# A change to a kernel

A Trainium2 kernel in Tile. Each change is traced through the code before it is run; then its result is given, and at the end why.

## The inputs

From the reference program:

~~~python
D_MODEL = 1024
BATCH = 1
SEQ = 2048
DEPTH = 1
DEC_BATCH = 8
DEC_SEQ = 8
PAST_LEN = 4096
PAGE_SIZE = 128
D_MIX = D_MODEL
HD_A = 64
H_A = (D_MIX // 2) // HD_A
D_A = H_A * HD_A
H_B = 4
DV_B = (D_MIX - D_A) // H_B
DK_B = DV_B // 2
D_B = H_B * DV_B
GATE_RANK = 16
GATE_TAU = 16.0
GLA_CHUNK = 64
DILATED = ((128, 1), (512, 4), (2048, 16))
MAX_WINDOW = 2048
BAND_BLOCK = 128
ROPE_THETA = 10000.0
EPS = 1e-6
SPLIT_SIZES = (D_A, D_A, D_A, H_B * DK_B, H_B * DK_B, D_B, GATE_RANK, D_A, D_B)
D_IN = sum(SPLIT_SIZES)
kernel_name = 'hymba_dilated_swa_gla_step'
_drawn_inputs = setup_inputs
def setup_inputs(seed: int = 0) -> dict:
    key = jax.random.key(seed)
    ks = jax.random.split(key, 13)
    win = min(MAX_WINDOW, PAST_LEN)
    nrm = lambda kk, shape, scale: scale * jax.random.normal(kk, shape, dtype=jnp.float32)
    return {
        'x_prompt': nrm(ks[0], (BATCH, SEQ, D_MODEL), 1.0),
        'x_sample': nrm(ks[1], (DEC_BATCH, DEC_SEQ, D_MODEL), 1.0),
        'cache_k_win': nrm(ks[2], (DEPTH, DEC_BATCH, win, H_A, HD_A), 1.0),
        'cache_v_win': nrm(ks[3], (DEPTH, DEC_BATCH, win, H_A, HD_A), 1.0),
        'state_gla': nrm(ks[4], (DEPTH, DEC_BATCH, H_B, DK_B, DV_B), 1.0),
        'norm_w': 1.0 + nrm(ks[5], (DEPTH, D_MODEL), 0.02),
        'w_in': nrm(ks[6], (DEPTH, D_MODEL, D_IN), D_MODEL ** -0.5),
        'w_gate_up': nrm(ks[7], (DEPTH, GATE_RANK, H_B * DK_B), GATE_RANK ** -0.5),
        'b_gate': nrm(ks[8], (DEPTH, H_B * DK_B), 0.1),
        'q_norm_w': 1.0 + nrm(ks[9], (DEPTH, HD_A), 0.02),
        'k_norm_w': 1.0 + nrm(ks[10], (DEPTH, HD_A), 0.02),
        'gla_norm_w': 1.0 + nrm(ks[11], (DEPTH, DV_B), 0.02),
        'w_out': nrm(ks[12], (DEPTH, D_MIX, D_MODEL), D_MIX ** -0.5),
    }
def setup_inputs(seed=0):
    import zlib
    import numpy as np
    out = dict(_drawn_inputs(seed))
    spreads = {}
    factors = {'q_norm_w': 62.511, 'gla_norm_w': 18.548}
    for name, (base, spread) in spreads.items():
        noise = np.random.default_rng([zlib.crc32(name.encode()), seed]).standard_normal(out[name].shape)
        drawn = base * np.exp(spread * noise) if base else spread * noise
        out[name] = __import__('jax').numpy.asarray(drawn.astype(out[name].dtype))
    for name, factor in factors.items():
        out[name] = (out[name] * factor).astype(out[name].dtype)
    return out
~~~

## The kernel

This version passes the check below. Parts that the changes do not touch are left out, as marked.

~~~python
from contextlib import ExitStack
import concourse.bass as bass
import concourse.tile as tile
from concourse import mybir
from concourse._compat import with_exitstack
F32 = mybir.dt.float32
F32R = mybir.dt.float32r
F16 = mybir.dt.float16
BF16 = mybir.dt.bfloat16
I32 = mybir.dt.int32
AF = mybir.ActivationFunctionType
ALU = mybir.AluOpType
AX = mybir.AxisListType
PSUM = bass.MemoryType.PSUM
DRAM = bass.MemoryType.DRAM
P = 128
D = 1024
# ... lines 18 to 43 left out
def tile_hymba(ctx: ExitStack, tc: tile.TileContext, A: dict):
# ... lines 45 to 47 left out
    dram = ctx.enter_context(tc.tile_pool(name="dram", bufs=1, space=DRAM))
# ... lines 49 to 79 left out
    cp = ctx.enter_context(tc.tile_pool(name="const", bufs=1))
# ... lines 81 to 95 left out
    def rsqrt(pool, out, ss, scale, n, w, tag, factor=1.0, eng=None):
# ... lines 97 to 99 left out
        (eng or DVE).tensor_scalar(v[:n], ss, scale, EPS, ALU.mult, ALU.add)
# ... lines 101 to 104 left out
        if w == 1:
            DVE.tensor_scalar(a[:n], r[:n], r[:n], half, ALU.mult, ALU.mult)
            DVE.tensor_scalar(a[:n], a[:n], v[:n], 1.5, ALU.mult, ALU.add)
            DVE.tensor_scalar(out, a[:n], r[:n], None, ALU.mult)
            return
        if eng is not None:
            eng.tensor_tensor(a[:n], r[:n], r[:n], ALU.mult)
            eng.tensor_tensor(a[:n], a[:n], v[:n], ALU.mult)
            eng.tensor_scalar(a[:n], a[:n], half, 1.5, ALU.mult, ALU.add)
# ... lines 114 to 117 left out
        DVE.scalar_tensor_tensor(out, a[:n], 1.5, r[:n], ALU.add, ALU.mult)
    class gla_core:
# ... lines 120 to 134 left out
        def turn(self):
# ... lines 136 to 140 left out
            DVE.tensor_reduce(
                dd[:C], prod[:C].rearrange("p c (h d) -> p (c h) d", d=64), AX.X, ALU.add
# ... lines 143 to 173 left out
        def decay(self):
# ... lines 175 to 190 left out
            for p in range(2):
                DVE.tensor_tensor_scan(
                    b[:, p, :], self.scan_m[:, :n], la[:, p, :], 0.0, ALU.mult, ALU.add
# ... lines 194 to 196 left out
        def front(self, li):
# ... lines 198 to 201 left out
            D = gt.tile([P, 2 * n], F32, name=f"D_{self.tagp}_{B}", tag="D", bufs=2)
# ... lines 203 to 309 left out
    WAIT = object()
    def weave(*parts, until=()):
        until = list(until or parts)
        parts = list(parts)
        for p in parts:
            p.append(0)
        while any(any(q is p for p in parts) for q in until):
            for p in sorted(parts, key=lambda p: (p[2] + 0.5) / p[1]):
                r = next(p[0], parts)
                if r is not WAIT:
                    break
            p[2] += 1
            if r is parts:
                parts = [q for q in parts if q is not p]
        return [[g, n - done] for g, n, done in parts]
    ck, cv = (A[n_][0].rearrange("b w h d -> b w (h d)") for n_ in ("cache_k_win", "cache_v_win"))
    W = S
    with ExitStack() as c1:
        ps_Y, ps_S, ps_P, ps_O = (
            c1.enter_context(tc.tile_pool(name=f"ps_{n}", bufs=2, space=PSUM)) for n in "YSPO"
        )
        kp = c1.enter_context(tc.tile_pool(name="p1c", bufs=1))
        sm = c1.enter_context(tc.tile_pool(name="sm", bufs=2))
        wp = c1.enter_context(tc.tile_pool(name="wp", bufs=3))
        c_in, c_dot, c_first, c_att, c_b3 = (ExitStack() for _ in range(5))
        def right(stack, name, bufs):
            return stack.enter_context(
                tc.tile_pool(name=name, bufs=bufs, side="right", reuse_waits="tile")
            )
        wr = right(c_in, "wr", 4)
        zp = right(c_in, "zp", 2)
        hp = right(c_in, "hp", 4)
        hps = right(c_in, "hps", 1)
        sk = right(c_dot, "sk", 2)
        xp = right(c_first, "xp", 2)
        at1 = c_att.enter_context(tc.tile_pool(name="at1", bufs=1))
        sp = c_att.enter_context(tc.tile_pool(name="sp", bufs=3))
        ptp = c_att.enter_context(tc.tile_pool(name="ptp", bufs=3))
        op = c_att.enter_context(tc.tile_pool(name="op", bufs=7))
        ap_ = c_att.enter_context(tc.tile_pool(name="ap", bufs=2))
        vp = c_att.enter_context(tc.tile_pool(name="vp", bufs=11))
# ... lines 351 to 367 left out
        def attend(tag, nh, nb, scores, mask, vf, nmf, denf, OT, pre=None, post=None, neg=-1.0):
            w = nb * P
            t = {}
            def qk():
# ... lines 372 to 382 left out
                for i in range(nh):
                    sl = slice(i * w, (i + 1) * w)
                    DVE.tensor_tensor_reduce(
                        s[:, sl], s_ps[:, sl], mask, neg, BIG, ALU.add, ALU.min, nmf(i)
# ... lines 387 to 416 left out
        def added(out, O):
# ... lines 418 to 421 left out
            DVE.tensor_tensor(out, o4[:, :, 0], l[:], ALU.add)
        xs, early = {}, []
        early_ht = ap_.tile([P, 4, 2, D], F16, name="early_ht", tag="kk", bufs=1)
        def fetch(t):
            n = NS if t == "s" else P
            if t in (0, 1, 2, 3):
                if t % 2 == 0:
                    early.append(ap_.tile([P, 2, D], F32, name=f"x_{t}", tag="qq"))
# ... lines 430 to 504 left out
        def load_w(name, between=(), behind=()):
# ... lines 506 to 511 left out
            for k in range(KT):
# ... lines 513 to 516 left out
                raws.append(raw)
                if k == KT // 2 - 1:
                    for f in between:
                        fetch(f)
            for f in behind:
                fetch(f)
# ... lines 523 to 573 left out
        def qk_take(nm_, i, g, z, inv, n, t, row0):
# ... lines 575 to 584 left out
            DVE.tensor_reduce(
                ss[:n, i * NH : (i + 1) * NH], sq[:n].rearrange("p (h d) -> p h d", h=NH),
                AX.X, ALU.add,
            )
            return i == g - 1
        def qk_post(names, n, t):
# ... lines 591 to 616 left out
            DVE.tensor_tensor(t1[:n, :g], t1[:n, :g], t2[:n, :g], ALU.add)
# ... lines 618 to 624 left out
        def post(name, z, inv, n, t):
            done.add((name, t))
# ... lines 627 to 687 left out
        def sample_sum(acc, w, hs, c0, ncol):
# ... lines 689 to 696 left out
            DVE.tensor_tensor(a[:, :ncol], a[:, :ncol], acc[:NS, :ncol], ALU.add)
# ... lines 698 to 714 left out
        def unit(m, pp, br, x):
# ... lines 716 to 757 left out
            for a in range(2):
# ... lines 759 to 770 left out
                out.append(attend(
# ... lines 772 to 828 left out
        sk_state = {"pool": sk}
        def dot(out, kt, qt, tag):
            sk = sk_state["pool"]
# ... lines 832 to 834 left out
        def sum_of(out, pr):
            DVE.tensor_reduce(
                out, pr[:].rearrange("p (u k d) -> p u k d", u=2, k=4), AX.X, ALU.add
# ... lines 838 to 840 left out
        def sample_keys(b, t):
            sk = sk_state["pool"]
            qt = sk_state["q", t] = sk.tile([P, 512], F32, name=f"qb_{b}_{t}", tag="qbc")
            SP.dma_start(qt[:], q_s[8 * b + t : 8 * b + t + 1, :].to_broadcast([P, 512]))
            k3 = sk_state["k3", t] = sk.tile([P, 512], F32, name=f"k3_{b}_{t}", tag="k3")
            SP.dma_start(k3[:], ck[b].rearrange("(m r) c -> r m c", r=16)[t])
            if t < 4:
                k2 = sk_state["k2", t] = sk.tile([P, 512], F32, name=f"k2_{b}_{t}", tag="k2")
                SP.dma_start(k2[:], ck[b, W - 512 : W, :].rearrange("(j r) c -> r j c", r=4)[t])
        def sample_scores(b, t):
            if t == 0:
                sk_state["sc"] = sk_state["pool"].tile(
                    [P, 2, 64], F32, name=f"sck_{b}", tag="sc"
                )
            sc = sk_state["sc"]
            out = sc[:].rearrange("p g (u t k) -> p g t u k", u=2, t=8)[:, :, t]
            qt = sk_state["q", t]
            dot(out[:, 1], sk_state["k3", t][:], qt[:], f"3_{b}_{t}")
            dot(out[:, 0], sk_state["k2", t % 4][:], qt[:], f"2_{b}_{t}")
            if t == 7:
                keep_scores(b, sc)
        def scores_of(batches):
            todo = [(b, t) for b in batches for t in (0, 4, 1, 5, 2, 6, 3, 7)]
            def step(i):
                if i < len(todo):
                    sample_keys(*todo[i])
                if i:
                    sample_scores(*todo[i - 1])
            return [lambda i=i: step(i) for i in range(len(todo) + 1)]
# ... lines 870 to 873 left out
        fetch("s")
# ... lines 875 to 920 left out
        work, side = deque(), deque()
        def pipeline():
# ... lines 923 to 927 left out
            while True:
                item = work.popleft() if work else None
                if item is None and stage == [None] * 3:
# ... lines 931 to 943 left out
        def pump():
            return next(pipe) is not False
        ahead = {}
        def project(name, tiles):
            w, inv = loaded[name]
            _, ncol = BLOCKS[name]
            halves = [(name, 0, ncol)] if name != "g" else [("g0", 0, 272), ("g1", 272, 256)]
            for t in tiles:
                if (name, t) in ahead:
                    reload(ahead[name, t])
                n = NS if t == "s" else P
                for part, o0, nc_ in halves:
                    acc = ps_Y.tile([P, 512], F32, name=f"acc_{part}_{t}", tag="Y")
                    if t == "s":
                        z = sample_sum(acc, w, hT[t], o0, nc_)
                        yield
                    else:
                        hi, lo = hT[t]
                        z = acc[:, :nc_]
                        cols = slice(o0, o0 + nc_)
                        for k in range(KT):
                            for i, (a_, p_) in enumerate(((hi, 0), (hi, 1), (lo, 0))):
                                PE.matmul(
                                    z, a_[:, k, :], w[:, p_, k, cols],
                                    start=(k == 0 and i == 0), stop=(k == KT - 1 and i == 2),
                                )
                            if k < KT - 1:
                                yield
                    post(part, z, inv, n, t)
                    yield
        def steps(name):
            return (2 if name == "g" else 1) * (NT * KT + 2)
        credit = rate = 0.0
        def dot_next():
            if side:
                side.popleft()()
        def first(m):
            tiles = list(range(4 * m, 4 * m + 4))
            if m == 0:
                for name in "vqk":
                    for t in (["s"] if name == "v" else []) + tiles:
                        yield from project(name, [t])
                        if name == "v":
                            if t == 0:
                                at_once(load_w("q"))
                            elif t == 3:
                                at_once(load_w("k", (), [4, 5, 6]))
                        elif name == "k":
                            fetch(t + 7)
                            prep(t + 4)
                return
            for t in tiles:
                for name in "vqk":
                    if (name, t) == ("q", 15):
                        at_once(load_w("qkb"))
                    yield from project(name, [t])
                    dot_next()
                if t < 9:
                    fetch(t + 7)
                if t < 12:
                    prep(t + 4)
            if m == 1:
                for name in "qk":
                    yield from project(name, ["s"])
        for m in range(4):
            for _ in first(m):
                credit += 3 * rate
                while credit >= 1:
                    credit -= 1
                    pump()
            queries(m, 0)
            for pp in range(2):
                for br in (1, 2):
                    for x in range(4):
# ... lines 1018 to 1024 stand in the diff
        uses = [(n_, t) for n_ in order for t in order[n_]]
        ahead.update((u, uses[i + 3][1]) for i, u in enumerate(uses[:-3]) if i)
        b3 = right(c_b3, "b3", 2)
        for r in range(16):
            work.extend(branch3(r))
        def attention():
            while pump():
                yield
        def rest(*names):
            for t in ["s"] + order[names[0]]:
                for name in names:
                    yield from project(name, [t])
        def dots():
            while side:
                side.popleft()()
                yield
        att = [attention(), 5.2 * len(work)]
        host = [rest("qkb"), steps("qkb")]
        weave(host, att, [chain(load_w("g"), load_w("vb")), 4 * KT], [dots(), len(side) + 3])
        c_b3.close()
        c_dot.close()
        c_att.close()
        c_gla = ExitStack()
        gst, gl, gt, gc = (
            c_gla.enter_context(tc.tile_pool(name=n_, bufs=b_, reuse_waits="tile"))
            for n_, b_ in (("gst", 1), ("gl", 2), ("gt", 1), ("gc", 1))
        )
        gpools = (gl, gt, ps_O, ps_S, ps_P)
        masks = gc.tile([P, len(LEVELS), 32], F32, name="gmask")
        scan_m = gc.tile([P, 256], F32, name="scan_m")
        wgu = gc.tile([17, 256], F32, name="wgu")
        def gla_tables():
            SP.dma_start(wgu[:16, :], A["w_gate_up"][0])
            SP.dma_start(wgu[16:17, :], A["b_gate"])
            SP.dma_start(scan_m[:], A["c_scan"])
            for r0 in (0, 64):
                SP.dma_start(
                    masks[r0 : r0 + 64], A["c_gmask"][r0 : r0 + 64, :, r0 // 2 : r0 // 2 + 32]
                )
        Sbd = []
        st = {"wgu": wgu, "E": [], "ks": [], "qbd": []}
        for lst, nm_, shape, m, eng in (
            (st["E"], "E", [P, 3, 256], 2, DVE), (st["ks"], "ks", [P, 512], 3, DVE),
            (st["qbd"], "qbd", [P, 2, 256], 3, DVE), (Sbd, "Sbd", [P, 2, 256], 2, POOL),
        ):
            for i in range(m):
                t = gst.tile(shape, F32, name=f"{nm_}{i}")
                eng.memset(t[:], 0.0)
                lst.append(t)
        full = gst.tile([P, 8, P], F32, name="full")
        POOL.memset(full[:], 0.0)
        mixed = set()
        ob_ss = kp.tile([P, 4 * (NT + 1)], F32, name="ob_ss")
        POOL.memset(ob_ss[:], 1.0)
        def at_heads(t):
            c = 0 if t == "s" else 4 * (t + 1)
            return ob_ss[:, c : c + 4]
        def chunk(core, gc):
            c, r0 = gc % 2, gc * P
            ebv = core.eb[:].rearrange("p a (c s) -> p a c s", s=P)
            vb = vbs.pop(gc)
            old, new = Sbd[gc % 2], Sbd[(gc + 1) % 2]
            U = ps_O.tile([P, 512], F32, name=f"U_{gc}", tag="O")
            for h in range(4):
                p, j = divmod(h, 2)
                PE.matmul(
                    U[64 * j : 64 * j + 64, p * P : (p + 1) * P],
                    core.kdt[:, c, 64 * h : 64 * h + 64], vb[:, h * P : (h + 1) * P],
                    start=True, stop=True,
                )
            O = ps_O.tile([P, 512], F32, name=f"O_{gc}", tag="O")
            for p in range(2):
                if gc:
                    PE.matmul(
                        O[:, p * 256 : (p + 1) * 256], core.qe[:, p, c * P : (c + 1) * P],
                        old[:, p, :], start=True, stop=False,
                    )
                for j in range(2):
                    h = 2 * p + j
                    PE.matmul(
                        O[:, h * P : (h + 1) * P], full[:, c * 4 + h, :],
                        vb[:, h * P : (h + 1) * P], start=(gc == 0), stop=(gc == 0 or j == 1),
                    )
            for p in range(2):
                for j in range(2):
                    sl = slice(64 * j, 64 * j + 64)
                    DVE.scalar_tensor_tensor(
                        new[sl, p, j * P : (j + 1) * P], old[sl, p, j * P : (j + 1) * P],
                        ebv[sl, p, c, P - 1 : P],
                        U[sl, p * P : (p + 1) * P], ALU.mult, ALU.add,
                    )
            gla_out(gt, O, P, r0, f"c{gc}", at_heads(gc))
            mixed.add(gc)
        vbs = {}
        def fetch_vb(gc):
            vb = vbs[gc] = gl.tile([P, 512], F32, name=f"vb_{gc}", tag="vb")
            SP.dma_start(vb[:], vb_d[gc * P : (gc + 1) * P, :])
        def upto(name, t):
            while (name, t) not in done:
                yield WAIT
        def gla_prompt():
            NE, NL = S // 256, len(LEVELS)
            cores = [
                gla_core(gpools, st, 256 * e, 256, P, LEVELS, scan_m, masks, f"e{e}", full)
                for e in range(NE)
            ]
            cores[0].load()
# ... lines 1132 to 1137 stand in the diff
            cores[0].decay()
            yield
            for e in range(NE + 1):
                core = cores[e] if e < NE else None
                last = cores[e - 1] if e else None
                nxt = cores[e + 1] if e + 1 < NE else None
                for s in range(NL + 2):
                    if core and s < NL:
                        core.front(s)
                    if last and s == 0:
                        last.turned()
                        for c in range(2):
                            yield from upto("vb", 2 * e - 2 + c)
                            fetch_vb(2 * e - 2 + c)
                    if core and s >= 2:
                        core.back(s - 2)
                    if last and s in (1, 2):
                        chunk(last, 2 * e - 3 + s)
                    if not core:
                        if s == 2:
                            return
                        yield
                        continue
                    if s == 3 and nxt:
                        yield from upto("g0", 2 * e + 3)
                        nxt.load()
                        nxt.load_gates()
                    if s == 5 and nxt:
                        nxt.turn()
                    if s == 6 and nxt:
                        nxt.decay()
                    if s == 7:
                        core.queries()
                        core.decayed(P)
                    if s == 8:
# ... lines 1173 to 1180 stand in the diff
            SP.dma_start(scn[:], A["c_scan_s"])
            bm = g1.tile([NS, 8], F32, name="bm")
# ... lines 1183 to 1188 stand in the diff
            DVE.memset(own[:], 0.0)
            E, ks, qbd = (
                own[:, 0:192].rearrange("p (i c) -> p i c", i=3), own[:, 192:320],
                own[:, 320:448].rearrange("p (i c) -> p i c", i=2),
            )
            own = {"wgu": wgu, "E": [E] * 2, "ks": [ks] * 3, "qbd": [qbd] * 3}
            core = gla_core(
                gpools, own, S, NS, NS, LEVELS[:3], scn, masks, "smp", keep=(g1, 1)
            )
            core.load()
            core.load_gates()
            core.turn()
            yield
            core.decay()
            yield
            for li in range(3):
                core.front(li)
                yield
                core.back(li)
            core.queries()
            core.decayed(8)
            core.turned()
            yield
            qe, eb, kdt, Am = core.qe, core.eb, core.kdt, core.Ac
            s0 = A["state_gla"][0]
            so = A["state_gla_sample"][0]
            ebv = eb[:].rearrange("p a (b t) -> p a b t", t=8)
            for p in range(2):
                qxs = g1.tile([P, 8, 72], F32, name=f"qxs_{p}", tag="qxs")
                POOL.memset(qxs[:], 0.0)
                POOL.tensor_copy(
                    qxs[:, :, 0:8], qe[:, p, :].rearrange("p (b t) -> p b t", t=8)
                )
                S0 = g1.tile([P, 8, 256], F32, name=f"S0_{p}", tag="S0")
                POOL.memset(S0[:], 0.0)
                for j in range(2):
                    SP.dma_start(
                        S0[64 * j : 64 * j + 64, :, j * P : (j + 1) * P],
                        s0[:, 2 * p + j].rearrange("b k v -> k b v"),
                    )
                yield
                qxp = qxs[:].rearrange("p b s -> p (b s)")
                O = ps_O.tile([P, 512], F32, name=f"O_s{p}", tag="O")
                for bt in range(8):
                    PE.matmul(
                        O[:NS, 0:256], qxp[:, 64 * bt : 64 * bt + 64],
                        S0[:, bt, :], start=(bt == 0), stop=False,
                    )
                for j in range(2):
                    h = 2 * p + j
                    PE.matmul(
                        O[:NS, j * P : (j + 1) * P], Am[:NS, h, :],
                        vb[:, h * P : (h + 1) * P], start=False, stop=(j == 1),
                    )
                ob = g1.tile([NS, 256], F32, name=f"ob_s{p}", tag="ob")
                ACT.activation(ob[:], O[:NS, 0:256], AF.Copy)
                SP.dma_start(ob_d[S : S + NS, p * 256 : (p + 1) * 256], ob[:])
                for j in range(2):
                    h = 2 * p + j
                    jk = gt.tile([P, P], BF16, name=f"obq_s{h}", tag="obq", bufs=2)
                    ACT.activation(
                        jk[:NS], ob[:, j * P : (j + 1) * P], AF.Square,
                        accum_out=at_heads("s")[:NS, h : h + 1],
                    )
                yield
                for j in range(2):
                    h = 2 * p + j
                    js = slice(64 * j, 64 * j + 64)
                    sd = S0[js, :, j * P : (j + 1) * P]
                    for q in range(2):
                        sq = sd[:, 4 * q : 4 * q + 4, :]
                        vx = g1.tile([NS, 4, P], F32, name=f"vx_{h}_{q}", tag="vx")
                        POOL.tensor_tensor(
                            vx[:],
                            vb[:, h * P : (h + 1) * P].unsqueeze(1).to_broadcast([NS, 4, P]),
                            bm[:, 4 * q : 4 * q + 4].unsqueeze(2).to_broadcast([NS, 4, P]),
                            ALU.mult,
                        )
                        POOL.tensor_tensor(
                            sq, sq,
                            ebv[js, p, 4 * q : 4 * q + 4, 7:8].to_broadcast([64, 4, P]), ALU.mult
                        )
                        U = ps_O.tile([P, 512], F32, name=f"U_s{h}{q}", tag="O")
                        PE.matmul(
                            U[js], kdt[:NS, 0, 64 * h : 64 * h + 64], vx[:], start=True, stop=True
                        )
                        DVE.tensor_tensor(
                            sq, sq, U[js].rearrange("p (b v) -> p b v", b=4), ALU.add
                        )
# ... lines 1278 to 1293 stand in the diff
                    yield WAIT
                with ExitStack() as order:
                    for p_ in st["pins"]:
                        order.enter_context(tc.issue_after(p_))
                    for out, pr in sums:
                        sum_of(out, pr)
                    if i > 1 and todo[i - 2][1] == 7:
                        keep_scores(todo[i - 2][0], scs.pop(0))
                    if i < len(todo):
                        sample_keys(*todo[i])
                    sums = []
                    if 0 < i <= len(todo):
                        b, t = todo[i - 1]
                        if t == 0:
                            scs.append(sk_state["pool"].tile(
                                [P, 2, 64], F32, name=f"sck_{b}", tag="sc"
                            ))
                        out = scs[-1][:].rearrange("p g (u t k) -> p g t u k", u=2, t=8)[:, :, t]
                        for g, k_ in ((1, sk_state["k3", t]), (0, sk_state["k2", t % 4])):
                            pr = sk_state["pool"].tile(
                                [P, 512], F32, name=f"pr{g}_{b}_{t}", tag="pr", bufs=4
                            )
                            POOL.tensor_tensor(pr[:], k_[:], sk_state["q", t][:], ALU.mult)
# ... lines 1317 to 1339 stand in the diff
            SP.dma_start(
                A["state_gla_prompt"][0, 0, h], fin[64 * j : 64 * j + 64, p, j * P : (j + 1) * P]
            )
        c_gla.close()
        cb = c1.enter_context(tc.tile_pool(name="cb", bufs=2, reuse_waits="tile"))
        cb1 = c1.enter_context(tc.tile_pool(name="cb1", bufs=1, reuse_waits="tile"))
        place = lambda t: slice(0, 1) if t == "s" else slice(t + 1, t + 2)
        p2, smx, smxa = (cb1.tile([P, NT + 1], F32, name=n_) for n_ in ("p2", "smx", "smxa"))
        va = cb1.tile([P, 2], F32, name="va")
        for i, c_ in enumerate((2048.0 / M_SCALE, 1.0 / (P_SCALE * W_SCALE * H_SCALE * V_SCALE))):
            DVE.tensor_scalar(va[:, i : i + 1], powers["v"][:], c_, None, ALU.mult)
        ob_rs = cb1.tile([P, 4 * (NT + 1)], F32, name="ob_rs")
        rsqrt(cb1, ob_rs[:], ob_ss[:], 1.0 / 128.0, P, 4 * (NT + 1), "ob")
        def scales(c):
            DVE.tensor_scalar(p2[:, c], gmax["a"][:, c], va[:, 0:1], None, ALU.mult)
            DVE.tensor_scalar(
                p2[:, c], gmax["b"][:, c], 11.4 / M_SCALE, p2[:, c], ALU.mult, ALU.max
            )
            power(p2[:, c], p2[:, c])
            DVE.reciprocal(smx[:, c], p2[:, c])
            DVE.tensor_scalar(smxa[:, c], smx[:, c], va[:, 1:2], None, ALU.mult)
        def gates(t, n, rows):
            pool, tag = (cb1, "zs") if t == "s" else (cb, "z")
            z = pool.tile([P, 2, 512], F32, name=f"zl_{t}", tag=tag)
            for i, src in enumerate((ga_d, gb_d)):
                SP.dma_start(z[:n, i], src[rows, :])
            DVE.tensor_scalar(z[:n], z[:n], -80.0, None, ALU.max)
            a = cb1.tile([P, 2, 512], F32, name=f"sa_{t}", tag="sa")
            ACT.activation(a[:n], z[:n], AF.Exp, scale=-1.0)
            ACT.activation(a[:n], a[:n], AF.Ln, bias=ones[:n])
            ACT.activation(a[:n], a[:n], AF.Exp, scale=-1.0)
            for i, n_ in enumerate("ab"):
                DVE.tensor_tensor_reduce(
                    z[:n, i], z[:n, i], a[:n, i], 1.0, 0.28, ALU.mult, ALU.max,
                    gmax[n_][:n, place(t)],
                )
            scales(place(t))
            return z[:, 0], z[:, 1]
        def normed(t, n, rows):
            pool, tag = (cb1, "obs") if t == "s" else (cb, "ob")
            ob = pool.tile([P, 512], F32, name=f"obl_{t}", tag=tag)
            SP.dma_start(ob[:n], ob_d[rows, :])
            c = 0 if t == "s" else 4 * (t + 1)
            for h in range(4):
                s = slice(h * P, (h + 1) * P)
                ACT.activation(ob[:n, s], ob[:n, s], AF.Copy, scale=ob_rs[:n, c + h : c + h + 1])
            return ob
        ident16 = cb1.tile([P, P], F16, name="ident16")
        DVE.tensor_copy(ident16[:], ident[:])
        def parts_of(tag, mix):
            mt = cb.tile([P, 2, D], F16, name=f"mt_{tag}", tag="mt")
            ACT.activation(mt[:, 0], mix[:], AF.Copy)
            DVE.tensor_tensor(mt[:, 1], mix[:], mt[:, 0], ALU.subtract)
            return mt
        def turned(tag, mt):
            mhl = cb.tile([P, 2, KT, P], F16, name=f"mh_{tag}", tag="mh")
            for a in range(2):
                pt = ps_S.tile([P, KT, P], F16, name=f"tm_{tag}_{a}", tag="S")
                for k in range(KT):
                    PE.transpose(pt[:, k, :], mt[:, a, k * P : (k + 1) * P], ident16[:])
                ACT.activation(mhl[:, a], pt[:], AF.Copy)
            return mhl[:, 0], mhl[:, 1]
        def sample_parts(mix):
            n = NS
            mh = cb.tile([P, KT, P], F16, name="mh_s", tag="mh")
            for half in (1, 0):
                pt = ps_P.tile([P, 512], F32, name=f"mt_s_{half}", tag="PT")
                for i in range(4):
                    k = 4 * half + i
                    PE.transpose(
                        pt[:, i * n : (i + 1) * n], mix[:n, k * P : (k + 1) * P], ident[:n, :n]
# ... lines 1411 to 1416 left out
        def finish(tag, n, mixed_parts, xsrc, ydst):
# ... lines 1418 to 1425 left out
            for nh in range(2):
# ... lines 1427 to 1443 left out
                for r0 in range(0, P, n):
                    DVE.scalar_tensor_tensor(
                        x[:n, cs], Y[r0 : r0 + n], inv[:n], x[:n, cs], ALU.mult, ALU.add
# ... lines 1447 to 1449 left out
        def combine(t):
# ... lines 1451 to 1453 left out
                SP.dma_start(oc[:, g].rearrange("p h d -> p (h d)"), src[rows, :])
            mix = cb.tile([P, D], F32, name=f"mix_{t}", tag="mix")
            ga, gw = gates(t, P, rows)
            ob = normed(t, P, rows)
            nm = oc[:, :, :, 65]
            den = oc[:, :, :, 64]
            mn = cb.tile([P, NH], F32, name=f"mn_{t}", tag="mn")
            w = cb.tile([P, 3, NH], F32, name=f"w_{t}", tag="w")
            dw = cb.tile([P, 3, NH], F32, name=f"dw_{t}", tag="dw")
            DVE.tensor_reduce(mn[:], nm.rearrange("p g h -> p h g"), AX.X, ALU.min)
            DVE.tensor_tensor(
                w[:], nm, mn[:].unsqueeze(1).to_broadcast([P, 3, NH]), ALU.subtract
            )
            ACT.activation(w[:], w[:], AF.Exp, scale=-1.0)
            DVE.tensor_tensor(dw[:], w[:], den, ALU.mult)
            DVE.tensor_reduce(mn[:], dw[:].rearrange("p g h -> p h g"), AX.X, ALU.add)
            DVE.reciprocal(mn[:], mn[:])
            DVE.scalar_tensor_tensor(
                w[:], w[:], smxa[:, place(t)], mn[:].unsqueeze(1).to_broadcast([P, 3, NH]),
                ALU.mult, ALU.mult,
            )
            DVE.scalar_tensor_tensor(mix[:, 512:], ob[:], smx[:, place(t)], gw, ALU.mult, ALU.mult)
            ts_ = []
            for g, eng in ((0, DVE), (1, POOL), (2, POOL)):
                t_ = cb1.tile([P, NH, HD], F32, name=f"tc_{t}_{g}", tag=f"t{g}")
                eng.tensor_tensor(
                    t_[:], oc[:, g, :, 0:64],
                    w[:, g].unsqueeze(2).to_broadcast([P, NH, HD]), ALU.mult,
                )
                ts_.append(t_)
            DVE.tensor_tensor(ts_[0][:], ts_[0][:], ts_[1][:], ALU.add)
            POOL.tensor_tensor(ts_[0][:], ts_[0][:], ts_[2][:], ALU.add)
            DVE.tensor_tensor(
                mix[:, 0:512], ts_[0][:].rearrange("p h d -> p (h d)"), ga, ALU.mult
            )
            return parts_of(t, mix)
        def sample_out():
            mix = cb.tile([P, D], F32, name="mix_s", tag="mix")
            (ga, gw), ob = mixes.pop("s")
            oa = cb1.tile([P, 512], F32, name="oa_s", tag="t1")
            for u in range(2):
                SP.dma_start(oa[:NS, 256 * u : 256 * u + 256], oa_d[NS * u : NS * u + NS, :])
            for i, (a_, b_) in enumerate(((oa, ga), (ob, gw))):
                DVE.scalar_tensor_tensor(
                    mix[:NS, 512 * i : 512 * i + 512], a_[:NS], smx[:NS, place("s")], b_[:NS],
                    ALU.mult, ALU.mult,
                )
            yield from finish("s", NS, sample_parts(mix), x_s, y_s)
        mixes = {}
        def first_mixes():
            for t in range(2):
                while ("gb", 9 + t) not in done:
                    yield WAIT
                mixes[t] = combine(t)
                yield
            while ("gb", 14) not in done:
                yield WAIT
            mixes[0] = turned(0, mixes[0])
        def prompt_out():
            for t in range(NT):
                rows = slice(t * P, (t + 1) * P)
                if t == NT // 2:
                    at_s = slice(S, S + NS)
                    mixes["s"] = gates("s", NS, at_s), normed("s", NS, at_s)
                if t == NT - 1:
                    while "attended" not in mixed:
                        yield WAIT
                    yield from sample_out()
                for i, _ in enumerate(finish(f"{t}", P, mixes.pop(t), x_p[rows, :], y_p[rows, :])):
                    if i == 1 and t + 2 < NT:
                        mixes[t + 2] = combine(t + 2)
# ... lines 1525 to 1531 stand in the diff
            DVE.tensor_copy(inv_o[:, nh : nh + 1], loaded[f"o{nh}"][1][:])
        inv_y = cb1.tile([P, NT + 1, 2], F32, name="inv_y")
        out = [prompt_out(), 2 * NT * KT + 30]
        ssk = right(c1, "sk2", 2)
        ss1 = right(c1, "ss1", 1)
        hm = ss1.tile([P, 4], F32, name="hm")
        SP.dma_start(hm[:], A["c_hm"])
        P3x = ss1.tile([P, 4, 8, 36], F32, name="P3x")
        POOL.memset(P3x[:], 0.0)
        P2x = ss1.tile([P, 4, 4, 36], F32, name="P2x")
        POOL.memset(P2x[:], 0.0)
        qx = ss1.tile([P, 4, 8, 32], F32, name="qx")
        POOL.memset(qx[:], 0.0)
        vs_t = ss1.tile([NS, 512], F32, name="vs_t")
        SP.dma_start(vs_t[:], v_d[S : S + NS, :])
        ksT = ss1.tile([P, 4, NS], F32, name="ksT")
        QUADS = [(u, bb) for u in range(2) for bb in range(2)]
        def sample_new():
            for nm_, src in (("q", q_d), ("k", k_d)):
                x = ssk.tile([NS, 512], F32, name=f"ls_{nm_}", tag="k1")
                SP.dma_start(x[:], src[S : S + NS, :])
                pt = ps_P.tile([P, 512], F32, name=f"ts_{nm_}", tag="PT")
                for p in range(4):
                    PE.transpose(
                        pt[:, p * NS : (p + 1) * NS], x[:, p * P : (p + 1) * P],
                        ident[:NS, :NS],
                    )
                ptv = pt[:, :256].rearrange("p (a c) -> p a c", a=4)
                if nm_ == "k":
                    ACT.activation(ksT[:], ptv, AF.Copy)
                else:
                    qv = qx[:].rearrange("p a b (t k) -> p a (b t) k", k=4)
                    for j in range(2):
                        js = slice(64 * j, 64 * j + 64)
                        for i in range(2):
                            DVE.tensor_copy(qv[js, i::2, :, 2 * i + j], ptv[js, i::2])
        def sample_pair(bp):
            Sc = ss1.tile([P, 2, 128], F32, name=f"Sc_{bp}", tag="Sc")
            SP.dma_start(
                Sc[:], sc_d[256 * bp : 256 * bp + 256, :].rearrange("(b p) c -> p b c", p=P)
            )
            R = ps_O.tile([P, 512], F32, name=f"R_{bp}", tag="O")
            Scg = ss1.tile([P, 4, 2, 32], F32, name=f"Scg_{bp}", tag="Scg")
            POOL.tensor_copy(
                Scg[:].rearrange("p x b c -> p b x c"),
                Sc[:].rearrange("p b (x c) -> p b x c", x=4),
            )
            for g in range(2):
                PE.transpose(
                    R[:, P + g * P : P + (g + 1) * P],
                    Scg[:, 2 * g : 2 * g + 2].rearrange("p u b c -> p (u b c)"), ident[:],
                )
            def scores(out, keys):
                for i in range(2):
                    for u, bb in QUADS:
                        PE.matmul(
                            out[64 * u + 32 * bb : 64 * u + 32 * bb + 32],
                            qx[:, 2 * u + i, 2 * bp + bb, :], keys(bb, 2 * u + i),
                            start=(i == 0), stop=(i == 1),
                        )
            scores(R[:, 384:448], lambda bb, p: ksT[:, p, :])
            yield
            k1Ts = []
            for bb in range(2):
                b = 2 * bp + bb
                k1 = ssk.tile([P, 512], F32, name=f"k1_{b}", tag="k1")
                SP.dma_start(k1[:], ck[b, W - 128 : W, :])
                pt = ps_P.tile([P, 512], F32, name=f"tk1_{b}", tag="PT")
                for p in range(4):
                    PE.transpose(
# ... lines 1602 to 1605 left out
                k1Ts.append(k1T)
# ... lines 1607 to 1614 left out
            DVE.tensor_tensor_reduce(
                pr[:], R[:, :448], sm_[:], -1.0, BIG, ALU.add, ALU.min, sml[:, 0:1]
# ... lines 1617 to 1622 left out
            DVE.tensor_tensor_reduce(
                pr[:, 384:], pr[:, 384:], mc[:], 1.0, 0.0, ALU.mult, ALU.add, sml[:, 2:3]
            )
            DVE.tensor_tensor(sml[:, 3:4], sml[:, 1:2], sml[:, 2:3], ALU.add)
# ... lines 1627 to 1661 left out
            for c in (0, 2):
                src.append((
# ... lines 1664 to 1667 left out
            for t in (0, 2, 4, 6):
                src.append((
# ... lines 1670 to 1687 left out
            DVE.tensor_reduce(oo[:], t_[:].rearrange("p (h d) -> p d h", h=4), AX.X, ALU.add)
# ... lines 1689 to 1695 left out
        def sample_attention():
# ... lines 1697 to 1699 left out
            mixed.add("attended")
        weave(out, [sample_attention(), 4 * 16])
# ... lines 1702 to 1783 left out
~~~

## The check

Each version is built for the chip and then run in the instruction-level simulator with its race detector on. The run must end, and the outputs must be finite and agree with the reference within bounds. A version can fail by a data race, a semaphore race, a deadlock, NaN or inf, wrong values, a read of memory that it has not written, or a refusal by the build. The simulator fills memory that was never written with NaN and refuses most reads of bytes that still belong to an earlier tile. Tile gives a tile its slot at its first write; tiles of one tag take their slots in the order in which the code first writes them, while other ready work may be reordered; a deadlock over slots is found when the kernel is built.

## Change 1, to the kernel above

~~~diff
--- before.py
+++ after.py
@@ -1018,7 +1018,7 @@
                         work.extend(unit(m, pp, br, x))
             rate = 0.62
             if m == 1:
-                side.extend(scores_of(range(6)))
+                side.extend(scores_of(range(5)))
         c_first.close()
         order = {"qkb": [12, 13, 14, 15, *range(12)]}
         order.update((n_, list(range(NT))) for n_ in ("g", "gb"))
@@ -1132,6 +1132,7 @@
             yield from upto("g0", 1)
             cores[0].load_gates()
             gla_tables()
+            mixed.add("tables")
             yield
             cores[0].turn()
             yield
@@ -1173,8 +1174,8 @@
                         core.filled()
                     yield
         def sample_gla():
-            while "dots" not in mixed:
-                yield WAIT
+            for _ in range(11):
+                yield
             c_sg = ExitStack()
             g1 = c_sg.enter_context(tc.tile_pool(name="sg1", bufs=1, reuse_waits="tile"))
             scn = g1.tile([P, NS], F32, name="scan_s")
@@ -1183,6 +1184,8 @@
             SP.dma_start(bm[:], A["c_bm"])
             yield from upto("g0", "s")
             yield from upto("vb", "s")
+            while "tables" not in mixed:
+                yield WAIT
             vb = g1.tile([NS, 512], F32, name="vb_s")
             SP.dma_start(vb[:], vb_d[S : S + NS, :])
             own = g1.tile([P, 512], F32, name="own", tag="vx")
@@ -1278,16 +1281,17 @@
                         yield
                     SP.dma_start(so[:, h].rearrange("b k v -> k b v"), sd)
             c_sg.close()
+            mixed.add("sample")
             yield
         c_sk = ExitStack()
         def late_dots():
-            for _ in range(6):
+            for _ in range(18):
                 yield
+            while "sample" not in mixed:
+                yield WAIT
             scs = []
-            sk_state["pool"] = c_sk.enter_context(
-                tc.tile_pool(name="sk3", bufs=2, reuse_waits="tile")
-            )
-            todo = [(b, t) for b in range(6, 8) for t in (0, 4, 1, 5, 2, 6, 3, 7)]
+            sk_state["pool"] = right(c_sk, "sk3", 2)
+            todo = [(b, t) for b in range(5, 8) for t in (0, 4, 1, 5, 2, 6, 3, 7)]
             prods, sums = [], []
             for i in range(len(todo) + 2):
                 while "pins" not in st:
@@ -1317,23 +1321,20 @@
                             sums.append((out[:, g], pr))
                 yield
             c_sk.close()
-            mixed.add("dots")
         def beginning():
             for _ in range(15):
                 yield
         gla_all = [chain(beginning(), gla_prompt()), 74]
-        late = [late_dots(), 25]
+        sample, late = [sample_gla(), 62], [late_dots(), 36]
         host = [rest("g", "vb"), steps("g") + steps("vb")]
         fetch = [load_w("gb"), 2 * KT + 1]
-        left = weave(host, gla_all, fetch, late, until=[host, fetch])
-        late = [[late[0], 2] for g, n in left if g is late[0]]
-        late.append([sample_gla(), 32])
-        gla_all = [gla_all[0], 32]
+        left = weave(host, gla_all, fetch, sample, late, until=[host, fetch, sample])
+        late, gla_all = [late[0], 14], [gla_all[0], 27]
         host = [rest("gb"), steps("gb")]
         fetch = [chain(load_w("o0"), load_w("o1")), 4 * KT + 2]
-        left = weave(host, gla_all, fetch, *late, until=[gla_all, *late])
-        assert len(left) == 2
-        host, fetch = left
+        left = weave(host, gla_all, fetch, late, until=[gla_all])
+        print("left", [n for _, n in left])
+        host, fetch, *late = left
         fin = Sbd[NT % 2]
         for h in range(4):
             p, j = divmod(h, 2)
@@ -1525,7 +1526,7 @@
                     if i == 2 * KT - 6 and t + 1 < NT:
                         mixes[t + 1] = turned(t + 1, mixes[t + 1])
                     yield
-        weave(host, fetch, [first_mixes(), 2])
+        weave(host, fetch, [first_mixes(), 2], *late)
         c_in.close()
         inv_o = cb1.tile([P, 2], F32, name="inv_o")
         for nh in range(2):
~~~

### Trace

1. Hunks in order.
- `scores_of(range(6))` becomes `range(5)`: key batches 0–4 go through `sk` (tags qbc, k3, k2, sc and pr).
- `mixed.add("tables")` follows `gla_tables()`, which traces the loads of `wgu`, `scan_m`, `masks`.
- `sample_gla` starts after 11 yields instead of after "dots", so `sg1` opens earlier on the left side.
- A wait for "tables" stands before `vb_s`.
- `mixed.add("sample")` follows `c_sg.close()`.
- `late_dots` has 18 yields, then waits for "sample"; `sk3` moves to the right side; batches are 5–7.
- `mixed.add("dots")` goes.
- The weaves are regrouped, with `left` printed and unpacked as `host, fetch, *late`.
- The weave with `first_mixes()` also takes `*late`.

2. Are all eight batches scored? Early: 5·8 = 40 items, 41 steps in `side`. The last step, i = 40, scores item 39, which is (4, 7), and calls `keep_scores`. Late: `range(5, 8)`, 24 items. `dots()` empties `side` before `c_dot.close()`, and its weave count is `len(side) + 3`, so it follows the new length. The union is 0–7, each once.

3. Late loop by hand. It runs `len(todo) + 2` = 26 trips. i = 0: keys of (5,0) only. i = 1: keys (5,4); a new `sc`; products of (5,0) with `k3[0]`, `k2[0]`. i = 2: sums of (5,0), keys (5,1), products of (5,4) with `k2[4 % 4]` = `k2[0]`, still valid since `sk_state["k2", 1]` is another key. i = 9: item 7, (5,7), is summed, then `todo[7][1] == 7` and `keep_scores(5, scs.pop(0))`. i = 8 had already loaded (6,0), and the second `sc` is appended at i = 9 after that pop; `sc` has 2 slots. i = 25: sums of (7,7) and its keep. `pr` has 4 slots, two per trip, freed by sums one trip later. Every entry of `sk_state` is written before its first read in the new pool.

4. Can the trace hang on WAIT? Weave 1 counts: host calls are 4 + 2 for "s", then 16·(16 + 8) = 384, so 390 yields, equal to `steps("g") + steps("vb")` = 260 + 130. The sample finishes its 11 yields near 11.5/62 = 0.19, host about 72. `("g0","s")` and `("vb","s")` are done within the first 6 host calls. "tables" comes at the 16th `gla_all` call, 15.5/74 = 0.21, whose own condition `upto("g0", 1)` is met around host call 38, before host 81. So the sample is released by a part that does not wait on it.

5. Sample yields: 11, then turn 1, decay 1, fronts 3, turned 1, then per p 2 + 4, then 1: 30 in all. With weight 62 it ends near 0.48. `late_dots` leaves its 18 yields near 18.5/36 = 0.51, so "sample" is already there. `until` also holds `sample`, so it cannot be dropped if it were slower. `"pins" not in st` waits on the prompt cores, whose setting line is left out; that wait is unchanged and the prompt is well under way by 0.51. No WAIT cycle.

6. Does anything still wait for "dots"? The only printed reader is the removed one, in `sample_gla`. What did that wait protect? It kept `sg1` and `sk3` from living together on the left. Now `late_dots` waits for "sample", added after `c_sg.close()`, so they remain exclusive in the opposite order. The space is therefore the old sum: gla pools plus one of them, plus the right pools of `c_in`.

7. Is pool nesting kept? Right: `wr`, `zp`, `hp`, `hps` lie underneath; `sk`, `xp`, `b3` were closed by `c_dot`, `c_first`, `c_b3`. `sk3` is on top and no other right pool opens until `sk2`, after the weave with `first_mixes()` and `c_in.close()`. Left: `c_sg` opens above gla pools and closes before `c_gla`. `sk3` on the right means `c_gla.close()` would be legal even with late work alive.

8. Tables: who writes what the sample core reads? `masks`, `wgu` are passed to it, and are read in `decay` and `back`. All stand after the new `while "tables" not in mixed`, and `gla_tables()` traces the DMAs just before the name is added, so dependency tracking sees writes before reads. `scn` and `bm` are loaded by the sample itself. `own` (tag vx) is memset before its views are read and before any `vx_{h}_{q}`. `at_heads("s")` lies in `ob_ss`, memset before the weave. `vb_d[S:S+NS]` is read after `upto("vb","s")`. All are covered.

9. Could earlier interleaving make a slot cycle in `gl`, `gt` or the PSUM pools? The core's bodies are mostly left out. What prints: `keep=(g1, 1)` supplies the sample with a separate pool, `load`, `load_gates` and `turn` of the sample are traced in one call, and `ps_O` tiles O, U are produced and consumed inside one call each. The old schedule also interleaved sample and prompt cores. New is the neighbourhood of `cores[0]`, whose turn and decay go through the same methods as `nxt.turn()` and `nxt.decay()`. No printed line yields a hold-and-wait; a residue remains.

10. Weave 2 and the unpacking. At weave 1's end (last fetch call at 17.5/17) gla has made 76 calls, late 37. If `NL` is 7 (the value of `LEVELS` is left out; `s == 8` needs at least that), gla has 15 + 3 + 72 + 2 = 92 yields, 93 calls, 17 left. The second weave ends at 16.5/27 = 0.61, host near 79 of 130, fetch near 21 of 34. With `NL` 8, 25 are left, ending at 24.5/27 = 0.91, host near 118 of 130. Either way host and fetch remain, so `host, fetch, *late = left` has two leading entries in that order. Late has 45 calls, 8 left, ending near 7.5/14 = 0.54.

11. If late ended or not: with it finished, `*late` is empty; otherwise its remainder joins the weave with `first_mixes()`, which waits for every part before `c_in.close()`. Reusing `late[0]` and `gla_all[0]` is safe on exhausted generators, which simply stop. At the counts above `c_sk.close()` precedes `c_gla.close()`, so `cb` and `cb1` do not share space with `sk3`.

12. Are the late scores written before they are read? `sample_pair` reads `sc_d`, traced after both weaves; every `keep_scores` is earlier in code order. `issue_after(p_)` only orders late instructions after prompt ones, and no prompt instruction needs data or a slot from late work.

13. Weighing: no certain fault appears. The riskiest new access is the sample core's early read of `masks` and `wgu`, closed by `while "tables" not in mixed`. The remaining risk is a slot cycle in the unseen core bodies. A pass is expected.

Verdict before the run: it passes the check (chance of passing: 83 in 100).

### Result

The version passed the check.

## Why change 1 passed

A near version read memory that it had not written, or went out of bounds:

~~~text
RuntimeError: Attempt to read data for sbuf tensor wgu_9349 (id: 1446) accessed memory that's potentially conflicting with
  - T3_k_14_8997 (line 784, id: 1408)
~~~

From that version to this one:

~~~diff
--- before.py
+++ after.py
@@ -1133,4 +1133,5 @@
             cores[0].load_gates()
             gla_tables()
+            mixed.add("tables")
             yield
             cores[0].turn()
@@ -1184,4 +1185,6 @@
             yield from upto("g0", "s")
             yield from upto("vb", "s")
+            while "tables" not in mixed:
+                yield WAIT
             vb = g1.tile([NS, 512], F32, name="vb_s")
             SP.dma_start(vb[:], vb_d[S : S + NS, :])
~~~

The weakest place is the early start of `sample_gla`. After 11 yields its next call has weave key 11.5/62 = 0.185. The call that traces `gla_tables()` is `gla_all`'s 16th, at 15.5/74 = 0.209. The two `upto` waits do not hold the sample back, because host posts `("g0", "s")` and `("vb", "s")` within its first 6 calls. Without another wait, the sample core reads `wgu` before the load that fills it appears in the program; its first `front` call comes only at 13.5/62 = 0.218, after the tables.

`while "tables" not in mixed: yield WAIT` closes this. The name is added directly after `gla_tables()`, so the writes precede the sample's reads in code order and Tile can order them by data.

The near version lacks just these lines. Its message names a read of `wgu` in conflict with `T3_k_14`, a tile whose bytes likely lay there earlier. The rule comes from the code and the message: a wait on a flag orders tracing only if the write is traced before the part that sets the flag yields. Before this change the sample waited for "dots" and ran in the second weave, after the tables had been traced.

Two other risks close in the printed code: the late loop covers batches 5 to 7, and "sample" keeps `sg1` and `sk3` apart.

On a chip. No chip run of this version is shown, and a pass in the simulator leaves that open.

The trace in hindsight. Steps 4 and 8 decided it. They found that the sample leaves its 11 yields at 0.185, before the tables at 0.209, and named the wait that closes the gap; the near version's message confirms that `wgu` is the table that would be read too early.

Recounted: 41 early steps, 390 host yields, 30 sample yields, 45 late calls with 8 left, and 93 or 101 `gla_all` calls.

Step 9 rested on core bodies that are left out and step 10 on an unprinted `LEVELS`. The pass settles the slot-cycle doubt for the build and the unpacking of `left`; which `NL` holds stays open.

To carry over. When a generator in a weave is moved earlier, compare its progress key with that of the part that traces the loads of each shared tile, and look for a flag set after those loads that it waits on before its first read.
